# Order of the early prompt-expert rows and the convolution layer-norm steps on VectorE inside the latent q/k loop

A Trainium2 kernel in raw Bass, reviewed for correctness before it was run.

## The reference

~~~python
import math
import jax, jax.numpy as jnp
from jax import lax
import numpy as np
D_MODEL = 1024
BATCH = 1
SEQ = 128
DEPTH = 2
DEC_BATCH = 1
DEC_SEQ = 512
PAST_LEN = 128
GRID_W = 64
N_BRANCH = 4
BRANCH_W = 512
POOL_WINDOWS = (2, 4, 8, 16)
POOL_GROUP = BRANCH_W // len(POOL_WINDOWS)
NAT_HEADS = 8
NAT_HD = 64
NAT_WIN_R = 8
NAT_WIN_C = 16
NAT_QBLK = 16
NAT_KBLK = 2 * NAT_WIN_C
CONV_W = 31
DIFF_HEADS = 4
DIFF_HD = 64
POOL_IN = BRANCH_W
NAT_IN = 3 * NAT_HEADS * NAT_HD
CONV_IN = 2 * BRANCH_W
DIFF_IN = 2 * (DIFF_HEADS * 2 * DIFF_HD) + DIFF_HEADS * 2 * DIFF_HD
IN_COLS = POOL_IN + NAT_IN + CONV_IN + DIFF_IN
PEER_HEADS = 8
PEER_NKEYS = 128
PEER_N = PEER_NKEYS * PEER_NKEYS
PEER_DK = 256
PEER_TOPK = 16
PEER_CHUNK = 128
QBLOCK = 128
ROPE_BASE = 10000.0
EPS = 1e-6
NEG_INF = -1e30
kernel_name = 'hybrid_diffusion_pool_nat_conv_diff_peer_step'
F32 = jnp.float32
def rms_norm(x, g):
    xf = x.astype(F32)
    y = xf * lax.rsqrt(jnp.mean(xf * xf, axis=-1, keepdims=True) + EPS)
    return (y * g.astype(F32)).astype(x.dtype)
def layer_norm(x, g, b):
    xf = x.astype(F32)
    mu = jnp.mean(xf, axis=-1, keepdims=True)
    var = jnp.mean(jnp.square(xf - mu), axis=-1, keepdims=True)
    y = (xf - mu) * lax.rsqrt(var + EPS) * g.astype(F32) + b.astype(F32)
    return y.astype(x.dtype)
def modulation(cvec, w_ada, b_ada):
    mod = jax.nn.silu(cvec) @ w_ada + b_ada
    return jnp.split(mod[:, None, :], 6, axis=-1)
def modulate(x, g, shift, scale):
    return rms_norm(x, g) * (1 + scale) + shift
def map_query_blocks(fn, q):
    B, L = q.shape[:2]
    nb = L // QBLOCK
    qb = jnp.moveaxis(q.reshape((B, nb, QBLOCK) + q.shape[2:]), 1, 0)
    out = lax.map(fn, qb)
    return jnp.moveaxis(out, 0, 1).reshape((B, L) + out.shape[3:])
def axial_rope(x):
    L, hd = x.shape[1], x.shape[-1]
    half = hd // 2
    quarter = half // 2
    t = jnp.arange(L)
    freqs = ROPE_BASE ** (-jnp.arange(quarter, dtype=F32) / quarter)
    def rot(xa, pos):
        ang = pos.astype(F32)[:, None] * freqs
        cos = jnp.cos(ang)[None, :, None, :]
        sin = jnp.sin(ang)[None, :, None, :]
        x1 = xa[..., :quarter].astype(F32)
        x2 = xa[..., quarter:].astype(F32)
        return jnp.concatenate([x1 * cos - x2 * sin, x1 * sin + x2 * cos], axis=-1)
    out = jnp.concatenate([rot(x[..., :half], t // GRID_W), rot(x[..., half:], t % GRID_W)], axis=-1)
    return out.astype(x.dtype)
def pool_branch(u, pool_w, pool_scale):
    B, L, C = u.shape
    uf = u.astype(F32)
    cs = jnp.concatenate([jnp.zeros((B, 1, C), F32), jnp.cumsum(uf, axis=1)], axis=1)
    t = jnp.arange(L)
    outs = []
    for gi, w in enumerate(POOL_WINDOWS):
        sl = slice(gi * POOL_GROUP, (gi + 1) * POOL_GROUP)
        lo = jnp.clip(t - w // 2, 0, L)
        hi = jnp.clip(t + (w - w // 2), 0, L)
        csg = cs[..., sl]
        mean = (csg[:, hi] - csg[:, lo]) / (hi - lo).astype(F32)[None, :, None]
        d = (mean - uf[..., sl]).astype(u.dtype)
        outs.append(jnp.einsum('blc,ce->ble', d, pool_w[gi]))
    return jnp.concatenate(outs, axis=-1) * pool_scale
def conv_branch(z, conv_w, conv_b, ln_g, ln_b):
    a, b = jnp.split(z, 2, axis=-1)
    u = a * jax.nn.sigmoid(b)
    y = lax.conv_general_dilated(u, conv_w[:, None, :].astype(u.dtype), window_strides=(1,),
                                 padding=[(CONV_W // 2, CONV_W // 2)],
                                 dimension_numbers=('NWC', 'WIO', 'NWC'),
                                 feature_group_count=BRANCH_W) + conv_b
    return jax.nn.silu(layer_norm(y, ln_g, ln_b))
def softmax_attend(q, k, v):
    scale = q.shape[-1] ** -0.5
    def blk(qb):
        s = jnp.einsum('bqhd,bkhd->bhqk', qb, k, preferred_element_type=F32) * scale
        p = jax.nn.softmax(s, axis=-1).astype(v.dtype)
        return jnp.einsum('bhqk,bkhd->bqhd', p, v)
    return map_query_blocks(blk, q)
def nat_latent(q, k, v, ck, cv, rel_bias):
    B, L, H, hd = q.shape
    rows = L // GRID_W
    kr = min(NAT_WIN_R, rows)
    nj = GRID_W // NAT_QBLK
    scale = hd ** -0.5
    r = jnp.arange(rows)
    row_idx = jnp.clip(r - kr // 2, 0, rows - kr)[:, None] + jnp.arange(kr)[None, :]
    j = jnp.arange(nj)
    col_idx = jnp.clip(j * NAT_QBLK - NAT_WIN_C // 2, 0, GRID_W - NAT_KBLK)[:, None] + jnp.arange(NAT_KBLK)[None, :]
    def gather(a):
        ag = a.reshape(B, rows, GRID_W, H, hd)
        blk = ag[:, row_idx[:, None, :, None], col_idx[None, :, None, :]]
        return blk.reshape(B, rows, nj, kr * NAT_KBLK, H, hd)
    kb = gather(k)
    vb = gather(v)
    qg = q.reshape(B, rows, nj, NAT_QBLK, H, hd)
    s_loc = jnp.einsum('brjqhd,brjkhd->bhrjqk', qg, kb, preferred_element_type=F32) * scale
    qcol = j[:, None] * NAT_QBLK + jnp.arange(NAT_QBLK)[None, :]
    wstart = jnp.clip(qcol - NAT_WIN_C // 2, 0, GRID_W - NAT_WIN_C)
    kcol_rel = col_idx[:, None, :] - wstart[:, :, None]
    valid = (kcol_rel >= 0) & (kcol_rel < NAT_WIN_C)
    dcol = col_idx[:, None, :] - qcol[:, :, None]
    drow = row_idx - r[:, None]
    bias = rel_bias[:, (drow + NAT_WIN_R - 1)[:, None, None, :, None],
                    jnp.clip(dcol + NAT_WIN_C - 1, 0, 2 * NAT_WIN_C - 2)[None, :, :, None, :]]
    nloc = kr * NAT_KBLK
    bias = bias.reshape(H, rows, nj, NAT_QBLK, nloc).astype(F32)
    mask = jnp.broadcast_to(valid[:, :, None, :], (nj, NAT_QBLK, kr, NAT_KBLK)).reshape(nj, NAT_QBLK, nloc)
    s_loc = jnp.where(mask[None, None, None], s_loc + bias[None], NEG_INF)
    s_ctx = jnp.einsum('brjqhd,bchd->bhrjqc', qg, ck, preferred_element_type=F32) * scale
    p = jax.nn.softmax(jnp.concatenate([s_loc, s_ctx], axis=-1), axis=-1).astype(v.dtype)
    out = (jnp.einsum('bhrjqk,brjkhd->brjqhd', p[..., :nloc], vb)
           + jnp.einsum('bhrjqc,bchd->brjqhd', p[..., nloc:], cv))
    return out.reshape(B, L, H * hd)
def diff_split(z):
    B, L, _ = z.shape
    nq = DIFF_HEADS * 2 * DIFF_HD
    q = z[..., :nq].reshape(B, L, DIFF_HEADS, 2, DIFF_HD)
    k = z[..., nq:2 * nq].reshape(B, L, DIFF_HEADS, 2, DIFF_HD)
    v = z[..., 2 * nq:].reshape(B, L, DIFF_HEADS, 2 * DIFF_HD)
    return q, k, v
def diff_lambda(lam_p, l):
    lam_init = 0.8 - 0.6 * math.exp(-0.3 * l)
    lf = lam_p.astype(F32)
    lam = jnp.exp(jnp.sum(lf[0] * lf[1])) - jnp.exp(jnp.sum(lf[2] * lf[3])) + lam_init
    return lam, lam_init
def diff_attend(q, ks, vs, lam):
    scale = q.shape[-1] ** -0.5
    def blk(qb):
        s = jnp.concatenate([jnp.einsum('bqhid,bkhid->bhiqk', qb, kk, preferred_element_type=F32) for kk in ks], axis=-1) * scale
        p = jax.nn.softmax(s, axis=-1)
        pd = (p[:, :, 0] - lam * p[:, :, 1]).astype(vs[0].dtype)
        out = 0
        off = 0
        for vv in vs:
            n = vv.shape[1]
            out = out + jnp.einsum('bhqk,bkhe->bqhe', pd[..., off:off + n], vv)
            off += n
        return out
    return map_query_blocks(blk, q)
def merge_branches(h, branches, w_branch, w_gate, b_gate, w_out):
    gates = jax.nn.sigmoid(h @ w_gate + b_gate)
    merged = 0
    for i, y in enumerate(branches):
        merged = merged + gates[..., i * D_MODEL:(i + 1) * D_MODEL] * (y @ w_branch[i])
    return merged @ w_out
def mixer(h, lp, l, ctx):
    B, L, _ = h.shape
    z = h @ lp['w_in']
    o1 = POOL_IN
    o2 = o1 + NAT_IN
    o3 = o2 + CONV_IN
    zp, zn, zc, zd = z[..., :o1], z[..., o1:o2], z[..., o2:o3], z[..., o3:]
    y_pool = pool_branch(zp, lp['pool_w'], lp['pool_scale'])
    qn, kn, vn = [a.reshape(B, L, NAT_HEADS, NAT_HD) for a in jnp.split(zn, 3, axis=-1)]
    qn = rms_norm(qn, lp['nat_q_g'])
    kn = rms_norm(kn, lp['nat_k_g'])
    y_conv = conv_branch(zc, lp['conv_w'], lp['conv_b'], lp['conv_ln_g'], lp['conv_ln_b'])
    qd, kd, vd = diff_split(zd)
    qd = rms_norm(qd, lp['diff_q_g'])
    kd = rms_norm(kd, lp['diff_k_g'])
    lam, lam_init = diff_lambda(lp['diff_lambda_p'], l)
    if ctx is None:
        y_nat = softmax_attend(qn, kn, vn).reshape(B, L, BRANCH_W)
        o_diff = diff_attend(qd, (kd,), (vd,), lam)
        new_ctx = (kn, vn, kd, vd)
    else:
        ck_n, cv_n, ck_d, cv_d = ctx
        y_nat = nat_latent(qn, kn, vn, ck_n, cv_n, lp['nat_rel_bias'])
        qd = axial_rope(qd.reshape(B, L, 2 * DIFF_HEADS, DIFF_HD)).reshape(qd.shape)
        kd = axial_rope(kd.reshape(B, L, 2 * DIFF_HEADS, DIFF_HD)).reshape(kd.shape)
        o_diff = diff_attend(qd, (kd, ck_d), (vd, cv_d), lam)
        new_ctx = None
    y_diff = (rms_norm(o_diff, lp['diff_subln_g']) * (1 - lam_init)).reshape(B, L, BRANCH_W)
    out = merge_branches(h, (y_pool, y_nat, y_conv, y_diff), lp['w_branch'], lp['w_gate'], lp['b_gate'], lp['w_out'])
    return out, new_ctx
def peer_ffn(h, w_query, sub_keys, u_tab, v_tab):
    B, L, D = h.shape
    nc = (B * L) // PEER_CHUNK
    def chunk(hc):
        qry = (hc @ w_query).reshape(-1, PEER_HEADS, 2, PEER_DK // 2)
        s = jnp.einsum('thpk,hpnk->thpn', qry, sub_keys, preferred_element_type=F32)
        s1, i1 = lax.top_k(s[:, :, 0], PEER_TOPK)
        s2, i2 = lax.top_k(s[:, :, 1], PEER_TOPK)
        cand = (s1[..., :, None] + s2[..., None, :]).reshape(-1, PEER_HEADS, PEER_TOPK * PEER_TOPK)
        sc, ci = lax.top_k(cand, PEER_TOPK)
        e = (jnp.take_along_axis(i1, ci // PEER_TOPK, axis=-1) * PEER_NKEYS
             + jnp.take_along_axis(i2, ci % PEER_TOPK, axis=-1))
        g = jax.nn.softmax(sc, axis=-1)
        act = jax.nn.gelu(jnp.einsum('thkd,td->thk', u_tab[e], hc, preferred_element_type=F32), approximate=False)
        return jnp.einsum('thk,thkd->td', (g * act).astype(hc.dtype), v_tab[e])
    y = lax.map(chunk, h.reshape(nc, PEER_CHUNK, D))
    return y.reshape(B, L, D)
def trunk_layer(x, mod, lp, l, ctx):
    sh1, sc1, g1, sh2, sc2, g2 = mod
    h = modulate(x, lp['norm1_g'], sh1, sc1)
    y, new_ctx = mixer(h, lp, l, ctx)
    x = x + g1 * y
    h = modulate(x, lp['norm2_g'], sh2, sc2)
    x = x + g2 * peer_ffn(h, lp['peer_w_query'], lp['peer_sub_keys'], lp['peer_u'], lp['peer_v'])
    return x, new_ctx
def setup_inputs(seed: int = 0) -> dict:
    key = jax.random.key(seed)
    ks = iter(jax.random.split(key, 48))
    D = D_MODEL
    def nrm(shape, s):
        return jax.random.normal(next(ks), shape, F32) * s
    def gain(shape):
        return 1.0 + nrm(shape, 0.02)
    return {
        'x_prompt': nrm((BATCH, SEQ, D), 1.0),
        'x_sample': nrm((DEC_BATCH, DEC_SEQ, D), 1.0),
        'cache_nat_k': nrm((DEC_BATCH, DEPTH, PAST_LEN, NAT_HEADS, NAT_HD), 1.0),
        'cache_nat_v': nrm((DEC_BATCH, DEPTH, PAST_LEN, NAT_HEADS, NAT_HD), 1.0),
        'cache_diff_k': nrm((DEC_BATCH, DEPTH, PAST_LEN, DIFF_HEADS, 2, DIFF_HD), 1.0),
        'cache_diff_v': nrm((DEC_BATCH, DEPTH, PAST_LEN, DIFF_HEADS, 2 * DIFF_HD), 1.0),
        'c': nrm((DEC_BATCH, D), 1.0),
        'c_ctx': nrm((D,), 1.0),
        'w_ada': nrm((DEPTH, D, 6 * D), 0.5 * D ** -0.5),
        'b_ada': nrm((DEPTH, 6 * D), 0.02),
        'norm1_g': gain((DEPTH, D)),
        'norm2_g': gain((DEPTH, D)),
        'w_in': nrm((DEPTH, D, IN_COLS), D ** -0.5),
        'pool_w': nrm((DEPTH, len(POOL_WINDOWS), POOL_GROUP, POOL_GROUP), POOL_GROUP ** -0.5),
        'pool_scale': gain((DEPTH, BRANCH_W)),
        'nat_q_g': gain((DEPTH, NAT_HD)),
        'nat_k_g': gain((DEPTH, NAT_HD)),
        'nat_rel_bias': nrm((DEPTH, NAT_HEADS, 2 * NAT_WIN_R - 1, 2 * NAT_WIN_C - 1), 0.1),
        'conv_w': nrm((DEPTH, CONV_W, BRANCH_W), CONV_W ** -0.5),
        'conv_b': nrm((DEPTH, BRANCH_W), 0.02),
        'conv_ln_g': gain((DEPTH, BRANCH_W)),
        'conv_ln_b': nrm((DEPTH, BRANCH_W), 0.02),
        'diff_q_g': gain((DEPTH, DIFF_HD)),
        'diff_k_g': gain((DEPTH, DIFF_HD)),
        'diff_lambda_p': nrm((DEPTH, 4, DIFF_HD), 0.1),
        'diff_subln_g': gain((DEPTH, 2 * DIFF_HD)),
        'w_branch': nrm((DEPTH, N_BRANCH, BRANCH_W, D), BRANCH_W ** -0.5),
        'w_gate': nrm((DEPTH, D, N_BRANCH * D), D ** -0.5),
        'b_gate': nrm((DEPTH, N_BRANCH * D), 0.02),
        'w_out': nrm((DEPTH, D, D), D ** -0.5),
        'peer_w_query': nrm((DEPTH, D, PEER_HEADS * PEER_DK), D ** -0.5),
        'peer_sub_keys': nrm((DEPTH, PEER_HEADS, 2, PEER_NKEYS, PEER_DK // 2), (PEER_DK // 2) ** -0.5),
        'peer_u': nrm((DEPTH, PEER_N, D), D ** -0.5),
        'peer_v': nrm((DEPTH, PEER_N, D), PEER_HEADS ** -0.5),
    }
def reference(x_prompt, x_sample, cache_nat_k, cache_nat_v, cache_diff_k, cache_diff_v, c, c_ctx,
              w_ada, b_ada, norm1_g, norm2_g, w_in, pool_w, pool_scale, nat_q_g, nat_k_g, nat_rel_bias,
              conv_w, conv_b, conv_ln_g, conv_ln_b, diff_q_g, diff_k_g, diff_lambda_p, diff_subln_g,
              w_branch, w_gate, b_gate, w_out, peer_w_query, peer_sub_keys, peer_u, peer_v):
    xp = x_prompt
    xs = x_sample
    nat_ks, nat_vs, diff_ks, diff_vs = [], [], [], []
    for l in range(DEPTH):
        lp = {
            'norm1_g': norm1_g[l], 'norm2_g': norm2_g[l], 'w_in': w_in[l],
            'pool_w': pool_w[l], 'pool_scale': pool_scale[l],
            'nat_q_g': nat_q_g[l], 'nat_k_g': nat_k_g[l], 'nat_rel_bias': nat_rel_bias[l],
            'conv_w': conv_w[l], 'conv_b': conv_b[l], 'conv_ln_g': conv_ln_g[l], 'conv_ln_b': conv_ln_b[l],
            'diff_q_g': diff_q_g[l], 'diff_k_g': diff_k_g[l], 'diff_lambda_p': diff_lambda_p[l],
            'diff_subln_g': diff_subln_g[l],
            'w_branch': w_branch[l], 'w_gate': w_gate[l], 'b_gate': b_gate[l], 'w_out': w_out[l],
            'peer_w_query': peer_w_query[l], 'peer_sub_keys': peer_sub_keys[l],
            'peer_u': peer_u[l], 'peer_v': peer_v[l],
        }
        mod_ctx = modulation(c_ctx[None, :], w_ada[l], b_ada[l])
        xp, (nk, nv, dk, dv) = trunk_layer(xp, mod_ctx, lp, l, None)
        nat_ks.append(nk)
        nat_vs.append(nv)
        diff_ks.append(dk)
        diff_vs.append(dv)
        mod_lat = modulation(c, w_ada[l], b_ada[l])
        ctx = (cache_nat_k[:, l], cache_nat_v[:, l], cache_diff_k[:, l], cache_diff_v[:, l])
        xs, _ = trunk_layer(xs, mod_lat, lp, l, ctx)
    state_nat_k = jnp.stack(nat_ks, axis=1)
    state_nat_v = jnp.stack(nat_vs, axis=1)
    state_diff_k = jnp.stack(diff_ks, axis=1)
    state_diff_v = jnp.stack(diff_vs, axis=1)
    return (xp, xs, state_nat_k, state_nat_v, state_diff_k, state_diff_v)
_drawn_inputs = setup_inputs
def setup_inputs(seed=0):
    import zlib
    import numpy as np
    out = dict(_drawn_inputs(seed))
    spreads = {}
    factors = {'cache_nat_k': 3.671,
     'cache_nat_v': 3.012,
     'norm1_g': 2.883,
     'norm2_g': 18.779,
     'pool_scale': 8.0,
     'nat_q_g': 22.898,
     'nat_k_g': 2.741,
     'nat_rel_bias': 46.443,
     'conv_b': 7.957,
     'conv_ln_g': 56.345,
     'conv_ln_b': 52.844,
     'diff_q_g': 8.0,
     'diff_lambda_p': 4.626,
     'diff_subln_g': 50.433,
     'b_gate': 8.0}
    for name, (base, spread) in spreads.items():
        noise = np.random.default_rng([zlib.crc32(name.encode()), seed]).standard_normal(out[name].shape)
        drawn = base * np.exp(spread * noise) if base else spread * noise
        out[name] = __import__('jax').numpy.asarray(drawn.astype(out[name].dtype))
    for name, factor in factors.items():
        out[name] = (out[name] * factor).astype(out[name].dtype)
    return out
~~~

## The kernel before

This version deadlocked:

~~~text
DeadlockException: Deadlock detected!
simulate(): machine quiescent with 9 timeline(s) still parked — deadlock:
  core 0 I-13504: parked on SemWait { wait: SyncWait { sync_type: semaphore, id: 213, ant_name: Some("cen_ok"), wait_mode: sem_ge_imm, wait_value: Some(2), wait_reg: None }, receive_overhead_ns: 8 }
  core 0 I-13505: parked on DeviceAcquire { device: Engine { engine: Activation, component: WAIT_STAGE }, role: OTHER, parts: DeviceParts { mask: 65535, mode: 0 } }
  core 0 I-13506: parked on DeviceAcquire { device: Engine { engine: Activation, component: WAIT_STAGE }, role: OTHER, parts: DeviceParts { mask: 65535, mode: 0 } }
  core 0 I-13507: parked on DeviceAcquire { device: Engine { engine: Activation, component: WAIT_STAGE }, role: OTHER, parts: DeviceParts { mask: 65535, mode: 0 } }
  core 0 I-13509: parked on DeviceAcquire { device: Engine { engine: Activation, component: WAIT_STAGE }, role: OTHER, parts: DeviceParts { mask: 65535, mode: 0 } }
  core 0 I-1487: parked on SemWait { wait: SyncWait { sync_type: semaphore, id: 108, ant_name: Some("w_done2"), wait_mode: sem_ge_imm, wait_value: Some(80), wait_reg: None }, receive_overhead_ns: 0 }
  core 0 I-24743: parked on SemWait { wait: SyncWait { sync_type: semaphore, id: 183, ant_name: Some("p_w"), wait_mode: sem_ge_imm, wait_value: Some(135), wait_reg: None }, receive_overhead_ns: 11 }
[cut]
~~~

Parts that the change does not touch are left out, as marked.

~~~python
import itertools
from contextlib import ExitStack
import concourse.bass as bass
import numpy as np
from concourse import mybir
F32 = mybir.dt.float32
U32 = mybir.dt.uint32
ALU = mybir.AluOpType
ACT = mybir.ActivationFunctionType
AX_X = mybir.AxisListType.X
ds = bass.ds
P = 128
D = 1024
KD = D // P
SEQ, LAT, PAST = 128, 512, 128
TOK = LAT + SEQ
NT = TOK // P
NL = LAT // P
DEPTH = 2
EPS = 1e-6
NEG_INF = -1e30
GRID_W, ROWS = 64, 8
NJ, QB, KB = 4, 16, 32
WIN_C, WIN_R = 16, 8
COL0 = [min(max(j * QB - WIN_C // 2, 0), GRID_W - KB) for j in range(NJ)]
CONV_W = 31
POOL_WINDOWS = (2, 4, 8, 16)
PAD = 16
BW = 512
HEADS, NKEYS, TOPK = 8, 128, 16
NEXP = NKEYS * NKEYS
LOWEST = -3.0e38
PAIRS = HEADS * TOPK
GH = HEADS // 2
GP = PAIRS // 2
RING = 6
NADA, ADA_GROUPS = 48, 3
C_CONV, C_POOL, C_V, C_QK, C_MERGE, C_OUT, C_QUERY, NCH = 0, 8, 12, 20, 36, 84, 92, 108
PASSES = [("A", 0, 0, 16), ("P", 0, 0, C_MERGE), ("A", 0, 16, NADA), ("P", 0, C_MERGE, NCH)]
# ... lines 40 to 44 left out
ORDER = [(_s, _l, _c) for _s, _l, _lo, _hi in PASSES for _c in range(_lo, _hi)]
PLACE = {_k: _q for _q, _k in enumerate(ORDER)}
NPOS = len(ORDER)
# ... lines 48 to 54 left out
S_PSC, S_CW, S_CB, S_LG, S_LB, S_SUB, S_BG = 0, 4, 128, 132, 136, 140, 141
NSMALL = 173
FRONT_TILES = 1
# ... lines 58 to 63 left out
LNM_AT, LNV_AT = 6, (11, 9)
EARLY = 16
def early_rows(l, n):
    count = len(qk_of(l))
    return range(EARLY * n // count, EARLY * (n + 1) // count)
JOBS = [("diff", h, t) for h in range(4) for t in range(NL)]
JOBS += [("nat", h, j) for h in range(8) for j in range(NL)]
NJOBS = len(JOBS)
NDIFF = 4 * NL
MAPS = [2 if kind == "diff" else 1 for kind, _, _ in JOBS]
MAP0 = [sum(MAPS[:n]) for n in range(NJOBS)]
NMAPS = sum(MAPS)
MAP_JOB = [(n, i) for n in range(NJOBS) for i in range(MAPS[n])]
assert NJOBS == NADA
K_RMS1, K_CONV, K_POOL, K_DV, K_NV, K_QK = 1, 4, 12, 16, 20, 24
K_LNM, K_PW, K_LNV, K_ATT = 42, 43, 44, 46
K_DR, K_MERGE, K_OUT, K_RMS2, K_QUERY, K_HN, PSTEPS = 59, 66, 98, 107, 110, 127, 129
K_TAPS, TAPS = K_POOL, 5
K_ADA = K_QK + 16
K_FRONT = K_QUERY + 2
PQK = ("dq", "dk", "nq", "nk")
PJOBS = [("diff", h) for h in range(4)] + [("nat", h) for h in range(8)]
PMAPS = [2 if kind == "diff" else 1 for kind, _ in PJOBS]
PMAP0 = [sum(PMAPS[:n]) for n in range(len(PJOBS))]
NPJ, NPM = len(PJOBS), sum(PMAPS)
PJOB_AT = {K_ATT + (2 * j if j < 4 else j + 4): j for j in range(NPJ)}
# ... lines 90 to 97 left out
H_SUMS, H_NORM, H_QUERY, H_HN, HSTEPS = 9, 10, 13, 30, 32
HC = 2 * P
NORM_AT = 16
ROUTE_FROM = gather_of(PSTEPS - 1) + 4
def half_of(k):
    return 2 + 36 * k // 10
UNIT, ENDS, TURN = {}, {}, {}
# ... lines 105 to 200 left out
NS = 8
ND = 4
NP = 4
# ... lines 204 to 228 left out
def backbone(nc, xT, cT, w, ada, small, rowg, lamrow, clay, poolw, subk, rope, edge, mask, bias, ckn, ckd,
             cvn, cvd, experts, y_prompt, y_sample, o_nk, o_nv, o_dk, o_dv):
    with ExitStack() as cx:
        def sb(name, shape, dt=F32):
            return cx.enter_context(nc.sbuf_tensor(name, shape, dt))
        def sem(name):
            return cx.enter_context(nc.semaphore(name))
        vscr = nc.dram_tensor("v_scratch", (LAT, BW), F32, kind="Internal").ap()
        qscr = nc.dram_tensor("q_scratch", (4, P, BW), F32, kind="Internal").ap()
        dscr = nc.dram_tensor("d_scratch", (FRONT_TILES * P, BW), F32, kind="Internal").ap()
# ... lines 239 to 243 left out
        T = sb("T", [P, 3200])
# ... lines 245 to 265 left out
        ps = cx.enter_context(nc.psum_tensor("ps", [P, 8, 512], F32))
# ... lines 267 to 273 left out
        PADDED = LAT + 2 * PAD
        yT = at(arena, 0, 16, LAT)
        U = at(arena, 4096, 4, PADDED)
# ... lines 277 to 316 left out
        PP = SEQ + 2 * PAD
# ... lines 318 to 611 left out
        def _(act):
# ... lines 613 to 822 left out
            for l in range(DEPTH):
# ... lines 824 to 845 left out
                QK = qk_of(l)
# ... lines 847 to 889 left out
                for n in range(NQ + 2):
# ... lines 891 to 894 left out
                    if n >= 2:
                        qk_out(n - 2)
                        prompt_weights(l, early_rows(l, n - 2))
                    if n == LNM_AT:
                        conv_squares()
# ... lines 900 to 1045 left out
        def _(v):
# ... lines 1047 to 1150 left out
            def prompt_mixer(l):
                S = lambda a, n=1: sm[:, a:a + n]
# ... lines 1153 to 1307 left out
                        if s == 0:
                            for t in front_tiles(l):
                                v.wait_ge(vb_out[t], 32 * l + 16)
                            if l:
                                v.wait_ge(f_out, 64)
                        v.scalar_tensor_tensor(dst, pgt[:, s % 2, :], 1.0, ps[:, 2 + s % 2, 0:P], ALU.add, ALU.mult).then_inc(p_br, 1)
                        if i:
                            v.wait_ge(p_br, 32 * l + s + 1)
                            own.tick(v.tensor_tensor(m, m, pprod[:, s % 2, :], ALU.add))
                        if k == K_OUT - 1:
                            own.wait()
                            v.sem_inc(p_merged, 1)
                    if K_OUT <= k < K_OUT + KD:
                        d = k - K_OUT
                        name = u(f"o{d}")
                        wait_unit(v, name)
                        v.scalar_tensor_tensor(xp[:, d, :], bank(name, P), mod[:, l, 16 + d, 1:2], xp[:, d, :], ALU.mult, ALU.add).then_inc(free_of(name), 1)
                    if k == K_RMS2 + 1:
                        inverse(2)
                        normed(pxs2)
                        shifted(2, pxs2)
                    n = k - K_QUERY - 1
                    if 0 <= n < 16:
                        name = u(f"s{n}")
                        wait_unit(v, name)
                        v.tensor_copy(pscores[:, n, :], bank(name, P)).then_inc(free_of(name), 1)
                    yield
            def prompt_route(l):
                for k in range(12, 16):
                    wait_freed(v, ("P", l, f"s{k}"))
                for g in range(2):
                    yield from route(l, proute, pscores[:, 8 * g:8 * g + 8, :], peidx[:, GP * g:GP * (g + 1)], pgate[:, GP * g:GP * (g + 1)],
                                     p_idx, p_top, lambda: need(v, p_acc, l * PAIRS))
            def prompt_soften(l):
                for g in range(2):
                    soften(proute, pgate[:, GP * g:GP * (g + 1)], p_gexp, 2 * l + g + 1, p_gok)
            def prompt_dot(l, i):
                if i < EARLY:
                    v.wait_ge(p_row0[i % 3], (l * ((EARLY + 2 - i % 3) // 3) + i // 3 + 1) * 16)
                else:
                    v.wait_ge(p_row[i % NP], (l * ((PAIRS - EARLY) // NP) + (i - EARLY) // NP + 1) * 16)
                if i == 0:
                    for name in ("hna", "hnb"):
                        wait_freed(v, ("P", l, name))
                e = row_of(i)[:, 0:D]
                d = stp[:, i:i + 1] if i < EARLY else pdots[:, i:i + 1]
                v.tensor_tensor_reduce(e, e, htok(NL), 1.0, 0.0, ALU.mult, ALU.add, d).then_inc(p_dot, 1)
            def prompt_add(l, i):
                v.wait_ge(p_w, l * PAIRS + i + 1)
                row = row_of(i)[:, D:2 * D]
                if i == 0:
                    v.tensor_scalar(yacc0, row, weight_of(i), None, ALU.mult).then_inc(p_acc, 1)
                else:
                    v.wait_ge(p_acc, l * PAIRS + i)
                    v.scalar_tensor_tensor(yacc0 if i < EARLY else yacc, row, weight_of(i), yacc0 if i <= EARLY else yacc, ALU.mult, ALU.add).then_inc(p_acc, 1)
            def prompt_rows(l, which):
                for i in which:
                    prompt_dot(l, i)
                    if i not in (0, EARLY):
                        prompt_add(l, i - 1)
            def mean_square(name, r):
                wait_unit(v, name)
                v.tensor_scalar(r, bank(name, r.shape[1]), 1.0 / D, EPS, ALU.mult, ALU.add).then_inc(free_of(name), 1)
            def inverse(l, r, n):
                v.wait_ge(root, 2 * l + n)
                own.link(v.reciprocal(r, r))
            def tile_mean(l, t):
                mean_square(("E", l, f"sum{t}"), trstd)
            def tile_scale(l, t):
                v.wait_ge(tile_root, t + 1)
                own.link(v.reciprocal(trstd, trstd))
                own.link(v.tensor_tensor(txs[t], x_sb[:, t], trstd.unsqueeze(1).broadcast_to([P, KD, P]), ALU.mult))
            def tile_mod(l, t):
                for k in range(KD):
                    op = v.tensor_scalar(h_sb[:, t, k, :], txs[t][:, k, :], amp[:, l + 1, 0, k, 0:1], mod[:, l + 1, k, 0:1], ALU.mult, ALU.add)
                    if t == NL - 1:
                        op.then_inc(h_ready, 1)
                if t < NL - 1:
                    op.then_inc(tile_h, 1)
            def norm_chunk(k):
                own.tick(v.tensor_tensor(xs[:, :, k, :], x_sb[:, 0:NL, k, :], tiles(rstd), ALU.mult))
            def mod_chunk(k):
                v.tensor_scalar(h_sb[:, 0:NL, k, :], xs[:, :, k, :], amp[:, 0, 0, k, 0:1], mod[:, 0, k, 0:1], ALU.mult, ALU.add).then_inc(h_ready, 1)
            def first_norm():
                v.wait_ge(x_in, 48)
                mean_square(("L", 0, "rms1"), rstd)
                yield
                inverse(0, rstd, 1)
                norm_chunk(0)
                for k in range(KD):
                    own.wait()
                    if k + 1 < KD:
                        norm_chunk(k + 1)
                    mod_chunk(k)
                    yield
            mixer = prompt_mixer(0)
            for _ in range(K_RMS1 + 2):
                next(mixer)
            modulation(0, 0, 16, (0,))
            norm = first_norm()
            for k in range(K_RMS1 + 2, PSTEPS):
                next(mixer)
                if k >= K_FRONT:
                    next(norm, None)
                if k == K_MERGE + 2:
                    modulation(0, 16, 48, (1,))
            for l in range(DEPTH):
                S = lambda a, n=1: sm[:, a:a + n]
                def u(name):
                    return ("L", l, name)
                def half_norm(b, k):
                    own.tick(v.tensor_tensor(xs2[:, :, k, :], x_sb[:, 2 * b:2 * b + 2, k, :], tiles(rstd2), ALU.mult))
                def half_mod(b, k):
                    v.tensor_scalar(h_sb[:, 2 * b:2 * b + 2, k, :], xs2[:, :, k, :], amp[:, l, 1, k, 0:1], mod[:, l, 24 + k, 0:1], ALU.mult, ALU.add).then_inc(h_ready, 1)
                def add_output(s, b, d):
                    name = (s, l, f"o{d}")
                    wait_unit(v, name)
                    x3 = x_sb[:, 2 * b:2 * b + 2, d, :]
                    v.scalar_tensor_tensor(x3, tiles(bank(name, HC)), mod[:, l, 16 + d, 0:1], x3, ALU.mult, ALU.add).then_inc(free_of(name), 1)
                def take_scores(s, b, n):
                    name = (s, l, f"s{n}")
                    wait_unit(v, name)
                    v.tensor_copy(scores[:, 2 * b:2 * b + 2, n, :], tiles(bank(name, HC))).then_inc(free_of(name), 1)
                if l == 0:
                    for _ in norm:
                        pass
                v.wait_ge(u_zero, l + 1)
                routing_steps = prompt_route(l) if l == 0 else iter(())
                def gate_block(c):
                    for _ in range(36):
                        next(routing_steps, None)
                    wait_unit(v, u(f"ca{c}"))
                    wait_freed(v, u(f"cb{c}"))
                    v.tensor_tensor(U[:, c, PAD:PAD + LAT], bank(u(f"ca{c}")), at(T, 512 + 512 * (c % 2), LAT), ALU.mult).then_inc(free_of(u(f"ca{c}")), 1)
                    wait_freed(v, u(f"ca{c}"))
                    v.sem_inc(u_ready, 1)
                for c in range(4 if l == 0 else 2):
                    gate_block(c)
                for pair in ((0, 1), (2, 3)):
                    for k in range(CONV_W):
                        if l and pair[0] == 0 and k in (10, 19):
                            gate_block(2 if k == 10 else 3)
                        for c in pair:
                            if k:
                                v.wait_ge(dve_own, own.n - 1)
                                col = S_CW + c * CONV_W + k
                                op = v.scalar_tensor_tensor(acc[:, c, :], U[:, c, 1 + k:1 + k + LAT], S(col), acc[:, c, :], ALU.mult, ALU.add)
                            else:
                                op = v.tensor_scalar(acc[:, c, :], U[:, c, 1:1 + LAT], S(S_CW + c * CONV_W), S(S_CB + c), ALU.mult, ALU.add)
                            own.tick(op)
                own.wait()
                v.sem_inc(conv_done, 1)
                NQ, Q0, LNV = len(qk_of(l)), qk_from(l), LNV_AT[l]
                QK = qk_of(l)
                def qk_mean(n):
                    o = (n % 2) * 8
                    v.wait_ge(qk_sq, Q0 + n + 1)
                    own.link(v.tensor_reduce(st[:, o:o + 8], at(T, (n % 2) * 512, 8, 64), AX_X, ALU.add))
                    v.tensor_scalar(st[:, o:o + 8], st[:, o:o + 8], 1.0 / 64, EPS, ALU.mult, ALU.add).then_inc(qk_ms, 1)
                def qk_norm(n):
                    b, t = QK[n]
                    o = (n % 2) * 8
                    qn = at(T, 1024 + (n % 2) * 512, 8, 64)
                    v.wait_ge(qk_root, Q0 + n + 1)
                    own.link(v.reciprocal(st[:, 16 + o:24 + o], st[:, o:o + 8]))
                    if n >= 2:
                        v.wait_ge(qk_tr, Q0 + n - 1)
                    name = u(f"{b}{t}")
                    src = bank(name).rearrange("p (h c) -> p h c", c=64)
                    v.tensor_tensor(qn, src, st[:, 16 + o:24 + o].unsqueeze(2).broadcast_to([P, 8, 64]), ALU.mult).then_inc(free_of(name), 1)
                    wait_freed(v, name)
                    g0 = {"nq": 0, "nk": 64, "dq": 128, "dk": 192}[b]
                    gain = rg[:, g0:g0 + 64].unsqueeze(1).broadcast_to([P, 8, 64])
                    if b[0] == "n":
                        v.tensor_tensor(qn, qn, gain, ALU.mult).then_inc(qk_fin, 1)
                        return
                    own.link(v.tensor_tensor(qn, qn, gain, ALU.mult))
                    rot = at(T, 2048, 8, 64)
                    turned_halves(qn, rot, t)
                    v.tensor_tensor(qn, qn, rot, ALU.add).then_inc(qk_fin, 1)
                rs = at(T, 2560, LAT)
                def conv_centre():
                    wait_unit(v, u("lnm"))
                    v.scalar_tensor_tensor(acc, bank(u("lnm")).unsqueeze(1).broadcast_to([P, 4, LAT]), -1.0 / BW, acc, ALU.mult, ALU.add).then_inc(free_of(u("lnm")), 1)
                    wait_freed(v, u("lnm"))
                    v.sem_inc(cen_ok, 1)
                def conv_variance():
                    wait_unit(v, u("lnv"))
                    v.tensor_scalar(rs, bank(u("lnv")), 1.0 / BW, EPS, ALU.mult, ALU.add).then_inc(free_of(u("lnv")), 1)
                def conv_norm():
                    v.wait_ge(croot, l + 1)
                    own.link(v.reciprocal(rs, rs))
                    v.tensor_tensor(acc, acc, rs.unsqueeze(1).broadcast_to([P, 4, LAT]), ALU.mult).then_inc(cnorm, 1)
                assert next(routing_steps, None) is None
                prompt_soften(l)
                for n in range(NQ + 1):
                    if n < NQ:
                        qk_mean(n)
                    if n >= 1:
                        qk_norm(n - 1)
                        prompt_rows(l, early_rows(l, n - 1))
                    if n == LNM_AT:
                        conv_centre()
                    if n == LNV:
                        conv_variance()
                    if n == LNV + 1:
                        conv_norm()
                prompt_add(l, EARLY - 1)
                def map_max(m):
                    n, i = MAP_JOB[m]
                    kind, h, t = JOBS[n]
                    o = (n % 2) * 8
                    v.wait_ge(s_ready, NMAPS * l + m + 1)
                    src = map_banks(m)[:, 0:job_width(kind)]
                    if kind == "nat":
                        v.wait_ge(bias_ok, 32 * l + NJ * h + t + 1)
                        loc = src[:, 0:ROWS * KB]
                        own.link(v.tensor_tensor(loc, loc, at(bsb, (h % 2) * 1024, NJ, ROWS * KB)[:, t, :], ALU.add))
                    own.link(v.tensor_reduce(st[:, o + 4 + i:o + 5 + i], src, AX_X, ALU.max))
                    v.tensor_scalar(st[:, o + i:o + i + 1], st[:, o + 4 + i:o + 5 + i], -1.0, None, ALU.mult).then_inc(m_ready, 1)
                def job_probs(n):
                    kind, h, t = JOBS[n]
                    width = job_width(kind)
                    o, maps = (n % 2) * 8, MAPS[n]
                    v.wait_ge(exp_done, NMAPS * l + MAP0[n] + maps)
                    P0 = at(T, (n % 2) * 1280, width)
                    P1 = at(T, (n % 2) * 1280 + TOK, width)
                    own.link(v.reciprocal(st[:, o + 6:o + 6 + maps], st[:, o + 2:o + 2 + maps]))
                    op = v.tensor_scalar(P0, P0, st[:, o + 6:o + 7], None, ALU.mult)
                    if kind == "diff":
                        own.tick(op)
                        own.link(v.tensor_tensor(st[:, o + 7:o + 8], st[:, o + 7:o + 8], lam[:, 4:5], ALU.mult))
                        op = v.scalar_tensor_tensor(P0, P1, st[:, o + 7:o + 8], P0, ALU.mult, ALU.add)
                    op.then_inc(pd_ready, 1)
                for n in range(NJOBS):
                    for m in maps_at(n, 1):
                        map_max(m)
                    job_probs(n)
                if l + 1 < DEPTH:
                    modulation(l + 1, 0, 48, (0, 1))
                for h in range(4):
                    wait_unit(v, u(f"dr{h}"))
                    v.tensor_scalar(droots[:, h, :], bank(u(f"dr{h}")), 1.0 / P, EPS, ALU.mult, ALU.add).then_inc(free_of(u(f"dr{h}")), 1)
                for h in range(4):
                    r = droots[:, h, :]
                    v.wait_ge(droot, 4 * l + h + 1)
                    own.link(v.reciprocal(r, r))
                    v.scalar_tensor_tensor(yT[:, 12 + h, :], yT[:, 12 + h, :], lam[:, 5:6], r, ALU.mult, ALU.mult).then_inc(y_diff, 1)
                for s in range(32):
                    dp, i, dd = s // 8, s % 8 // 2, s % 2
                    v.wait_ge(gate_evac, 32 * l + s + 1)
                    if dd:
                        wait_used(v, "L", l, C_MERGE + 12 * dp + 3 * i + 2)
                    else:
                        v.wait_ge(br_half, 16 * l + 4 * dp + i + 1)
                    m = merged[:, :, 2 * dp + dd, :]
                    def two(x):
                        return x.rearrange("p (b c) -> p b c", b=2)
                    dst = two(prod[:, s % 2, :]) if i else m
                    if i:
                        own.wait()
                    v.scalar_tensor_tensor(dst, two(gt[:, s % 2, :]), 1.0, two(ps[:, 2 + s % 2, :]), ALU.add, ALU.mult).then_inc(br_evac, 1)
                    if i:
                        v.wait_ge(br_evac, 32 * l + s + 1)
                        own.tick(v.tensor_tensor(m, m, two(prod[:, s % 2, :]), ALU.add))
                    if s == 31:
                        own.wait()
                        v.sem_inc(merged_ok, 1)
                    prompt_rows(l, prompt_rows_at("merge", s))
                for d in range(KD):
                    add_output("L", 0, d)
                    prompt_rows(l, prompt_rows_at("out", d))
                for d in range(KD - 4, KD):
                    wait_freed(v, u(f"o{d}"))
                mean_square(u("rms2"), rstd2)
                inverse(l, rstd2, 2)
                half_norm(0, 0)
                for k in range(KD):
                    own.wait()
                    if k + 1 < KD:
                        half_norm(0, k + 1)
                    half_mod(0, k)
                def second_half():
                    for k in range(HSTEPS):
                        if k < KD:
                            add_output("C", 1, k)
                        if k == H_SUMS:
                            for d in range(KD - 4, KD):
                                wait_freed(v, ("C", l, f"o{d}"))
                            mean_square(("C", l, "rms2"), rstd2)
                        if k == H_NORM:
                            inverse(l, rstd2, 3)
                            for d in range(4):
                                half_norm(1, d)
                        if k == H_NORM + 1:
                            for d in range(4, KD):
                                half_norm(1, d)
                            own.wait()
                        if H_NORM < k <= H_NORM + 2:
                            for d in range(4):
                                half_mod(1, 4 * (k - H_NORM - 1) + d)
                        n = k - H_QUERY - 1
                        if 0 <= n < 16:
                            take_scores("C", 1, n)
                        yield
                def latent_route(t, g):
                    return route(l, lroute, scores[:, t, 8 * g:8 * g + 8, :], eidx[:, t % 2, GP * g:GP * (g + 1)], gate[:, t % 2, GP * g:GP * (g + 1)],
                                 idx_ready, top_ready, lambda: need(v, diag_ok, (l * NL + t - 1) * PAIRS))
                def latent_soften(t, g):
                    soften(lroute, gate[:, t % 2, GP * g:GP * (g + 1)], gexp, (l * NL + t) * 2 + g + 1, gate_ok)
                def add_experts(key, t):
                    wait_unit(v, key)
                    src = both(key).rearrange("p (k c) -> p k c", c=P)
                    s = 0 if t < NL else 1
                    for k in range(KD):
                        op = v.scalar_tensor_tensor(x_sb[:, t, k, :], src[:, k, :], mod[:, l, 40 + k, s:s + 1], x_sb[:, t, k, :], ALU.mult, ALU.add)
                    op.then_inc(free_of(key), 1)
                def dot_row(t, i):
                    n = (l * NL + t) * PAIRS + i
                    if i == 0:
                        if t >= 2:
                            v.wait_ge(diag_ok, (l * NL + t - 1) * PAIRS)
                        wait_freed(v, ("E", l, f"hn{t}"))
                    v.wait_ge(row_in[n % NS], (n // NS + 1) * 16)
                    e = rows[:, n % NS, 0:D]
                    v.tensor_tensor_reduce(e, e, htok(t), 1.0, 0.0, ALU.mult, ALU.add, dots[:, t % 2, i:i + 1]).then_inc(dot, 1)
                first = None
                for n in range(17):
                    if n < 16:
                        prompt_rows(l, prompt_rows_at("query", n))
                    if n >= 1:
                        take_scores("L", 0, n - 1)
                    if n == 8:
                        prompt_add(l, PAIRS - 1)
                        for k in range(4, 8):
                            wait_freed(v, u(f"s{k}"))
                        first = latent_route(0, 0)
                    if first:
                        for _ in range(10):
                            next(first, None)
                for _ in first:
                    pass
                for k in range(12, 16):
                    wait_freed(v, u(f"s{k}"))
                latent_soften(0, 0)
                later = l + 1 < DEPTH
                mixer = prompt_mixer(l + 1) if later else iter(())
                next_route = prompt_route(l + 1) if later else iter(())
                step_at = {gather_of(k) + 3 for k in range(PSTEPS)} if later else ()
                second, half_at = second_half(), {half_of(k) + 3 for k in range(HSTEPS)}
                for t in range(NL):
                    if t == 1:
                        for k in range(12, 16):
                            wait_freed(v, ("C", l, f"s{k}"))
                    at_dot = gates_at(t)
                    groups = [(0, 1), (1, 0), (1, 1)] if t == 0 else [(t + 1, 0), (t + 1, 1)] if t + 1 < NL else []
                    steps = itertools.chain(*[latent_route(*tg) for tg in groups])
                    for i in range(PAIRS):
                        here = t * PAIRS + i
                        dot_row(t, i)
                        for _ in range(1 + i % 2 if t else 2):
                            next(steps, None)
                        if i - 4 in at_dot:
                            latent_soften(*at_dot[i - 4])
                        if i == 12:
                            if t:
                                add_experts(("E", l, f"yn{t - 1}"), t - 1)
                            else:
                                add_experts(("E", l, "ynP"), NL)
                                wait_freed(v, ("E", l, "ynP"))
                                v.sem_inc(p_x, 1)
                        if here in half_at:
                            next(second)
                        if here in step_at:
                            next(mixer)
                        if here >= ROUTE_FROM:
                            for _ in range(2):
                                next(next_route, None)
                        if later and t:
                            if i == NORM_AT + 6:
                                tile_mean(l, t - 1)
                            if i == NORM_AT + 12:
                                tile_scale(l, t - 1)
                            if i == NORM_AT + 13:
                                tile_mod(l, t - 1)
                    assert next(steps, None) is None
                assert next(mixer, None) is None and next(next_route, None) is None
                add_experts(("E", l, f"yn{NL - 1}"), NL - 1)
                if later:
                    tile_mean(l, NL - 1)
                    tile_scale(l, NL - 1)
                    tile_mod(l, NL - 1)
        @block.tensor
        def _(pe):
            pe.wait_ge(csil_ok, 1)
            pe.wait_ge(pool_own, 3)
            def modulation_part(l, n, k):
                if k == 0:
                    need(pe, ada_rows, ADA_GROUPS * l + n - 1)
                c0 = 16 * n + 2 * k
                for c in (c0, c0 + 1):
                    wait_chunk(pe, "A", l, c)
                for g in range(4):
                    c = c0 + g // 2
                    mm = pe.matmul(ps[32 * g:32 * g + 32, row_bank(l, n), :], csil32[:, k, :], chunk_of("A", l, c)[:, g % 2 * 512:(g % 2 + 1) * 512],
                                   start=(k == 0), stop=(k == KD - 1), skip_group_check=True)
# ... lines 1714 to 1905 left out
            for l in range(DEPTH):
# ... lines 1907 to 1939 left out
                QK = qk_of(l)
# ... lines 1941 to 2156 left out
def kernel(**inputs):
# ... lines 2158 to 2211 left out
    mask = np.tile(m, (ROWS, 1, 1))
# ... lines 2213 to 2234 left out
    args = {k: nc.dram_tensor(k, v.shape, F32, kind="ExternalInput").ap() for k, v in arrays.items()}
    args |= {k: nc.dram_tensor(k, s, F32, kind="ExternalOutput").ap() for k, s in outs.items()}
# ... lines 2237 to 2242 left out
~~~

## The change

While the latent q/k units are normalised, VectorE also does the convolution's layer norm and the first 16 prompt expert rows, and ScalarE runs the matching squares, roots and gate weights. The change issues `conv_centre` and `conv_variance` before the prompt rows of the same trip. ScalarE then has its inputs for the convolution before VectorE begins to wait for row weights. `conv_norm` stays behind the rows, because it waits for a root that ScalarE computes in the meantime.

~~~diff
--- before.py
+++ after.py
@@ -1504,13 +1504,14 @@
                     if n < NQ:
                         qk_mean(n)
                     if n >= 1:
                         qk_norm(n - 1)
-                        prompt_rows(l, early_rows(l, n - 1))
                     if n == LNM_AT:
                         conv_centre()
                     if n == LNV:
                         conv_variance()
+                    if n >= 1:
+                        prompt_rows(l, early_rows(l, n - 1))
                     if n == LNV + 1:
                         conv_norm()
                 prompt_add(l, EARLY - 1)
                 def map_max(m):
~~~

## The check

The check is the build for the chip, then a run in the instruction-level simulator with its race detector on. The run must end, and the outputs must be finite and agree with the reference within bounds. The ways it can end:

A. it passes
B. a data race: two accesses to the same memory (SBUF, PSUM or DRAM) that nothing orders, a PSUM bank conflict among them
C. a semaphore race: a wait that different increments can meet, or an increment or clear that is not ordered with a wait and can change what the wait sees
D. deadlock or hang: instructions wait on each other for ever, whether the build finds the cycle, the simulator stops, or the run times out
E. NaN or inf turns up in an output or on the way
F. wrong values: finite, but they differ from the reference by more than the check allows
G. a read of memory that was never written or still holds another tile's data, or an access out of bounds
H. the build refuses the kernel: no space, an operand or instruction that the hardware rules do not allow, or a check of the builder such as low-precision accumulation
I. the chip stops the program with an error

## The review, before the run

**The old cycle, in numbers.** The stuck VectorE wait is `p_w >= 135`. In `prompt_add` that is `l * PAIRS + i + 1` with l = 1 and i = 6. ScalarE is stuck on `cen_ok >= 2`, which is layer 1.

A q/k count of 12 in layer 1 fits this. `early_rows(1, n)` is then {0},{1},{2,3},{4},{5},{6,7},{8},{9},{10,11},{12},{13},{14,15}. At trip 6 VectorE runs rows {6,7}, and add 6 needs weight 6. ScalarE issues weight 6 only in its own trip 7, after `conv_squares()` at the end of trip 6. `conv_squares()` needs `cen_ok`, which VectorE gave only after the rows. With 16 units each trip has one row, so layer 0 passed.

**Trip 6 after the change.** VectorE runs `qk_mean(6)`, `qk_norm(5)`, `conv_centre()`, then rows {6,7}. `conv_centre` waits only for unit `lnm`, whose input was closed by `conv_done` before the loop. ScalarE gets `cen_ok` and reaches trip 7. There `qk_out(5)` has its `qk_norm(5)`. `prompt_dot(7)` is issued before `prompt_add(6)`, so weights 6 and 7 both have their dots. Even a batched `prompt_weights` would not stall.

**Could `lnm` depend on the rows?** Rows use no PSUM unit and feed nothing to TensorE before `ynP`. ScalarE's trip-6 weights use row {5}, whose dot VectorE issued in trip 5. No edge leads back.

**Trip 9 in layer 1 (`LNV_AT[1]`).** Rows {10,11} make add 10 wait for ScalarE's trip 10. If ScalarE takes the convolution root at trip 9, `conv_variance` must come before the rows. It now does. The `lnv` unit needs the squares, which were released at trip 6.

**Trip 10.** Row {12} makes add 11 wait for weight 11. ScalarE issues that in trip 10, and both dots were issued in VectorE's trip 9. `conv_norm` then waits for `croot >= l + 1`. A root at ScalarE trip 9, 10 or 11 is reachable, since the rows ahead of `conv_norm` do not need anything from `conv_norm`.

**Trip 12 and the tail.** Rows {14,15} make add 14 wait for ScalarE's trip 13, which exists because its loop is `range(NQ + 2)`. `prompt_add(l, EARLY - 1)` then takes weight 15.

**Earlier double rows.** Rows {2,3} at trip 3 have the same one-trip-ahead need and had already passed in layer 1. That supports the bank rotation and the `qk_sq` slots.

**Layer 0.** Each row set has one element, so add n−2 at trip n needs the weight from ScalarE's trip n. The new order only releases `cen_ok` and `rs` sooner.

**Semaphore counts.** The diff adds and removes no increment. `p_row0` counts 6, 5 and 5 rows per layer, matching `(EARLY + 2 - i % 3) // 3`. `p_row` counts 28 per slot. `prompt_dot`, `prompt_add`, `conv_centre` and `conv_variance` never tick `own`, so its build-time counts are unchanged.

**Data order.** `conv_centre` rewrites `acc` after `wait_unit` on `lnm`, so TensorE has finished reading it. `wait_freed` then precedes `v.sem_inc(cen_ok, 1)`, so the signal marks a landed write. The Trainium skill's VectorE page says program order alone does not make such a write visible, and this code does not rely on it. `rs` is T[2560:3072], clear of the squares (0–1024), `qn` (1024–2048) and `rot` (2048–2560). The row operations chain through `p_acc` and `p_dot`.

**PSUM.** The relative order of `qk_norm`, `conv_centre` and `conv_variance` is unchanged, so bank evacuation keeps its order.

**Numerics.** No operand or formula changes.

**Least trusted.** The unseen ScalarE code after `conv_squares()` comes first, where the convolution root and the final activation are placed. TensorE's placement of `lnm` and `lnv` in the 12-unit layer is next. The rest of layer 1 has not run in the shown version, so an independent fault could surface there. Overlap of `conv_squares` with the rows is also new, but it needs aliased buffers to matter, and the in-flight row gathers would probably have clashed with those already.

Chances: A 0.74, B 0.06, C 0.02, D 0.11, E 0.01, F 0.03, G 0.01, H 0.01, I 0.01.

Forecast: A

## The result

The version passed the check.

## Why

**The cycle that the earlier run shows.** VectorE is in-order, and so is ScalarE. In the old VectorE trip, the rows (`prompt_rows`) stood before `conv_centre()`. On ScalarE, `prompt_weights(l, early_rows(l, n - 2))` stands before `conv_squares()` in a trip, and the weights of the next trip stand after it.

The log has one timeline at `cen_ok` 2, with others queued behind it at the Activation wait stage, and one at `p_w` 135. Only one `sem_inc(cen_ok, 1)` is issued per layer, so 2 means layer 1. In `prompt_add`, 135 is `128 + 6 + 1`, so row 6 was the missing weight.

**The unit count follows from these numbers.** `qk_of` is not printed. If ScalarE stands at the end of trip 6, it has issued weights below `80 // count`; the first missing one is 6, so count is 12 or 13. VectorE reaches add 6 together with dot 7, no later than trip 6, so `96 // count` is at least 8. Only 12 fits.

So VectorE's trip 6 runs rows {6, 7}, and add 6 needs a weight from ScalarE's trip 7. ScalarE, ahead of that trip, waits for `cen_ok`. The increment stood behind add 6 on VectorE. Layer 0 has a single row there if its count is 16: add 4 needs a weight from ScalarE's trip 6, ahead of `conv_squares()`.

**Why the new order ends.** `conv_centre()` now precedes the rows and waits only for `lnm` and for its own write. ScalarE's trip-6 weights need dot 5, issued in VectorE's trip 5. ScalarE therefore passes `conv_squares()`, and trip 7 supplies weight 6. The passing run confirms that nothing behind `lnm` leads back to the rows that now follow `conv_centre()`.

Needing a weight one ScalarE trip ahead is not itself a fault. Rows {2, 3} at trip 3 have the same lead, and the old run went past `p_w` 131. The fault needed the signal to lie behind such a wait.

**The tail.** Rows {14, 15} at VectorE's trip 12 need ScalarE's trip 13. `range(NQ + 2)` includes it, and `prompt_add(l, EARLY - 1)` then finds weight 15. One ScalarE trip fewer would leave VectorE waiting (not run).

**The signal still means a landed write.** `wait_freed(v, u("lnm"))` stands between the write of `acc` and `v.sem_inc(cen_ok, 1)`. Without it the increment could fire early: the Trainium skill's page "PSUM — Partial Sum Buffer" says a sequencer-only increment waits only for dispatch of earlier work. That slip is not run.

**Buffers.** `rs` is T[2560:3072]. The q/k reductions read T[0:1024], `qn` is T[1024:2048] and `rot` is T[2048:2560]. Issuing `conv_variance()` earlier meets none of them.

**What stays open.** Whether `conv_variance()` also had to move is not settled. At layer 1's trip 9, add 10 needs ScalarE's trip 10, so the old order would close a second cycle only if something ahead of that weight depends on `lnv` being taken. The lines that produce `croot` are left out, and moving `conv_centre()` alone is not run.

Placing the rows after `conv_norm()` as well is not run either. It would hang if ScalarE took the root after its trip-11 weight 12, whose dot is in VectorE's trip-10 rows. The `w_done2` waiter and the cut part of the log are not explained by the code shown.

## On a chip

The cure is an order of waits on two in-order engines and does not rest on the simulator's timing, as far as the printed code shows. The simulator's agreement with the reference does not measure the chip's activation accuracy; the Trainium skill's page "ScalarE: Activation LUTs" advises measuring where a kernel needs better than the table budgets. No chip run is shown.

## The review in hindsight

The forecast was right, and its first section decided it. The review turned `p_w >= 135` into row 6 of layer 1, wrote out the row sets for 12 units, and found that weight 6 comes from ScalarE's trip 7, behind the wait for `cen_ok`. It then looked for an edge from `lnm` back to the rows, which is one way the new order could have failed, and found none.

The use of rows {2, 3} was also sound: that one-trip lead had already been passed in layer 1 by the hanging version, so the lead alone need not hang.

Two points were weaker than they needed to be. "A q/k count of 12 in layer 1 fits this" offers 12 as one possibility, although the two parked values exclude every other count once ScalarE is placed at the end of trip 6. And "in-flight row gathers would probably have clashed with those already" is a guess, not a check of which memory `conv_squares()` uses; those lines are left out.

The 0.11 on deadlock was a fair price for the unprinted place of the convolution root.

## What to carry to other kernels

When two in-order engines exchange work in both directions inside one loop, list for each trip the waits and signals of both in code order, and look for a signal placed behind a wait whose producer stands behind the wait for that signal. Repeat the list for every layer with its real counts: an uneven split such as `16 * n // 12` puts two items in some trips and shifts the lead. Parked semaphore values from a hang can be solved for the layer, the item and even a loop count that is not in view.
